# Scheduling of the down-projection accumulation inside the layer-0 convolutional FFN

A Trainium2 kernel in Tile, reviewed for correctness before it was run.

## The reference

~~~python
import math
import functools
import jax
import jax.numpy as jnp
from jax import lax
import numpy as np
D_MODEL = 1024
BATCH = 1
SEQ = 256
DEPTH = 2
GRID_W = 64
CTX_LEN = 256
N_EVEN = (DEPTH + 1) // 2
N_ODD = DEPTH // 2
EPS = 1e-6
GLA_HEADS = 4
GLA_DK = D_MODEL // 16
GLA_DV = D_MODEL // 8
GLA_RANK = 16
GLA_TAU = 16.0
GLA_CHUNK = 64
ML_HEADS = 4
ML_D = D_MODEL // 8
ML_CONV = 3
ML_CHUNK = 64
D_INNER = 2 * D_MODEL
SSD_HEADDIM = 64
SSD_HEADS = D_INNER // SSD_HEADDIM
SSD_GROUPS = 4
SSD_HPG = SSD_HEADS // SSD_GROUPS
SSD_STATE = 128
SSD_CONV = 3
SSD_CHUNK = 128
D_FF = 2816
FFN_CONV = 3
GLA_QK = GLA_HEADS * GLA_DK
GLA_V = GLA_HEADS * GLA_DV
ML_W = ML_HEADS * ML_D
EVEN_SIZES = (GLA_QK, GLA_QK, GLA_V, GLA_V, ML_W, ML_W, ML_W, ML_W, 4 * ML_HEADS)
EVEN_IN = sum(EVEN_SIZES)
SSD_BC = SSD_GROUPS * SSD_STATE
SSD_CONV_CH = D_INNER + 2 * SSD_BC
ODD_SIZES = (D_INNER, SSD_CONV_CH, 2 * SSD_HEADS)
ODD_IN = sum(ODD_SIZES)
kernel_name = 'hybrid_gla_mlstm_ssd_prefix_dit'
def _split(a, sizes):
    return jnp.split(a, [int(s) for s in np.cumsum(sizes)[:-1]], axis=-1)
def rmsnorm(x, g):
    xf = x.astype(jnp.float32)
    y = xf * lax.rsqrt(jnp.mean(xf * xf, axis=-1, keepdims=True) + EPS)
    return (y * g.astype(jnp.float32)).astype(x.dtype)
def modulate(x, g, shift, scale):
    return rmsnorm(x, g) * (1 + scale) + shift
def dwconv1d(x, w, b):
    k_w = w.shape[0]
    t = x.shape[1]
    pad = k_w // 2
    xp = jnp.pad(x, ((0, 0), (pad, pad), (0, 0)))
    return sum(xp[:, j:j + t] * w[j] for j in range(k_w)) + b
def dwconv2d_grid(x, w, b, rows):
    bsz, t, ch = x.shape
    y = lax.conv_general_dilated(x.reshape(bsz, rows, GRID_W, ch), w[:, :, None, :], (1, 1), 'SAME',
                                 dimension_numbers=('NHWC', 'HWIO', 'NHWC'), feature_group_count=ch)
    return y.reshape(bsz, t, ch) + b
def to_chunks(a, size):
    bsz, t = a.shape[:2]
    return jnp.moveaxis(a.reshape(bsz, t // size, size, *a.shape[2:]), 1, 0)
def from_chunks(a):
    a = jnp.moveaxis(a, 0, 1)
    return a.reshape(a.shape[0], a.shape[1] * a.shape[2], *a.shape[3:])
def gla_scan(q, k, v, log_a, s0, with_out):
    size = GLA_CHUNK
    tri = jnp.tril(jnp.ones((size, size), dtype=bool))[None, :, :, None, None]
    def step(s, inp):
        qc, kc, vc, lac = inp
        cum = jnp.cumsum(lac.astype(jnp.float32), axis=1)
        c_end = cum[:, -1]
        k_end = kc * jnp.exp(c_end[:, None] - cum)
        s_new = jnp.exp(c_end)[..., None] * s + jnp.einsum('bshk,bshv->bhkv', k_end, vc)
        if not with_out:
            return s_new, None
        rel = jnp.where(tri, cum[:, :, None] - cum[:, None, :], -jnp.inf)
        att = jnp.einsum('bthk,bshk,btshk->bhts', qc, kc, jnp.exp(rel))
        o = jnp.einsum('bhts,bshv->bthv', att, vc) + jnp.einsum('bthk,bhkv->bthv', qc * jnp.exp(cum), s)
        return s_new, o
    s, o = lax.scan(step, s0, tuple(to_chunks(a, size) for a in (q, k, v, log_a)))
    return (from_chunks(o) if with_out else None), s
def mlstm_scan(q, k, v, li, lf, state0, with_out):
    size = ML_CHUNK
    tri = jnp.tril(jnp.ones((size, size), dtype=bool))[None, :, :, None]
    def step(carry, inp):
        cmat, nvec, m = carry
        qc, kc, vc, lic, lfc = inp
        b = jnp.cumsum(lfc, axis=1)
        b_end = b[:, -1]
        w_end = b_end[:, None] - b + lic
        m_new = jnp.maximum(b_end + m, jnp.max(w_end, axis=1))
        decay = jnp.exp(b_end + m - m_new)
        ws = jnp.exp(w_end - m_new[:, None])
        c_new = decay[..., None, None] * cmat + jnp.einsum('bsh,bshk,bshv->bhkv', ws, kc, vc)
        n_new = decay[..., None] * nvec + jnp.einsum('bsh,bshk->bhk', ws, kc)
        if not with_out:
            return (c_new, n_new, m_new), None
        a_in = b + m[:, None]
        d_log = jnp.where(tri, b[:, :, None] - b[:, None, :] + lic[:, None, :], -jnp.inf)
        m_t = jnp.maximum(a_in, jnp.max(d_log, axis=2))
        dw = jnp.exp(d_log - m_t[:, :, None])
        aw = jnp.exp(a_in - m_t)
        sc = jnp.einsum('bthk,bshk->btsh', qc, kc) * dw
        num = aw[..., None] * jnp.einsum('bthk,bhkv->bthv', qc, cmat) + jnp.einsum('btsh,bshv->bthv', sc, vc)
        den = aw * jnp.einsum('bthk,bhk->bth', qc, nvec) + jnp.sum(sc, axis=2)
        h = num / jnp.maximum(jnp.abs(den), jnp.exp(-m_t))[..., None]
        return (c_new, n_new, m_new), h
    state, h = lax.scan(step, state0, tuple(to_chunks(a, size) for a in (q, k, v, li, lf)))
    return (from_chunks(h) if with_out else None), state
def ssd_scan(x, dt, bm, cm, s0, with_out, A):
    size = SSD_CHUNK
    tri = jnp.tril(jnp.ones((size, size), dtype=bool))[None, :, :, None, None]
    def step(s, inp):
        xc, dtc, bc, cc = inp
        cum = jnp.cumsum(dtc * A, axis=1)
        c_end = cum[:, -1]
        w_end = jnp.exp(c_end[:, None] - cum) * dtc
        s_new = jnp.exp(c_end)[..., None, None] * s + jnp.einsum('bsgh,bsgn,bsghp->bghpn', w_end, bc, xc)
        if not with_out:
            return s_new, None
        seg = jnp.where(tri, cum[:, :, None] - cum[:, None, :], -jnp.inf)
        cb = jnp.einsum('btgn,bsgn->btsg', cc, bc)
        w = jnp.exp(seg) * cb[..., None] * dtc[:, None]
        y = (jnp.einsum('btsgh,bsghp->btghp', w, xc)
             + jnp.exp(cum)[..., None] * jnp.einsum('btgn,bghpn->btghp', cc, s))
        return s_new, y
    s, y = lax.scan(step, s0, tuple(to_chunks(a, size) for a in (x, dt, bm, cm)))
    return (from_chunks(y) if with_out else None), s
def bidir_scan(scan_f, scan_b, ctx_f, lat_f, ctx_b, lat_b, init, ctx_out):
    def one_dir(scan_fn, ctx_args, lat_args):
        yc, s_ctx = scan_fn(*ctx_args, init, ctx_out)
        yl, _ = scan_fn(*lat_args, s_ctx, True)
        return yc, yl
    def rev(a):
        return jnp.flip(a, axis=1)
    yc_f, yl_f = one_dir(scan_f, ctx_f, lat_f)
    yc_b, yl_b = one_dir(scan_b, [rev(a) for a in ctx_b], [rev(a) for a in lat_b])
    yl = yl_f + rev(yl_b)
    yc = (yc_f + rev(yc_b)) if ctx_out else None
    return yc, yl
def even_features(h, w_in, a1, a2, ab, conv_w, conv_b, gate_b):
    bsz, t, _ = h.shape
    gq, gk, gv, gg, mq, mk, mv, mo, mg = _split(h @ w_in, EVEN_SIZES)
    log_a = [(jax.nn.log_sigmoid(((h @ a1[d]) @ a2[d] + ab[d]).astype(jnp.float32)) / GLA_TAU)
             .reshape(bsz, t, GLA_HEADS, GLA_DK) for d in range(2)]
    qk = jax.nn.silu(dwconv1d(jnp.concatenate([mq, mk], axis=-1), conv_w, conv_b))
    mq, mk = jnp.split(qk, 2, axis=-1)
    gates = (mg + gate_b).astype(jnp.float32).reshape(bsz, t, 4, ML_HEADS)
    return {
        'gla_q': gq.reshape(bsz, t, GLA_HEADS, GLA_DK) * GLA_DK ** -0.5,
        'gla_k': gk.reshape(bsz, t, GLA_HEADS, GLA_DK),
        'gla_v': gv.reshape(bsz, t, GLA_HEADS, GLA_DV),
        'gla_g': gg,
        'la_f': log_a[0], 'la_b': log_a[1],
        'ml_q': mq.reshape(bsz, t, ML_HEADS, ML_D),
        'ml_k': mk.reshape(bsz, t, ML_HEADS, ML_D) * ML_D ** -0.5,
        'ml_v': mv.reshape(bsz, t, ML_HEADS, ML_D),
        'ml_o': mo,
        'li_f': gates[:, :, 0], 'lf_f': jax.nn.log_sigmoid(gates[:, :, 1]),
        'li_b': gates[:, :, 2], 'lf_b': jax.nn.log_sigmoid(gates[:, :, 3]),
    }
def even_combine(f, o_gla, h_ml, gla_norm_g, ml_norm_g, w_out):
    bsz, t = o_gla.shape[:2]
    gla = rmsnorm(o_gla, gla_norm_g.reshape(GLA_HEADS, GLA_DV)).reshape(bsz, t, GLA_V) * jax.nn.silu(f['gla_g'])
    ml = jax.nn.sigmoid(f['ml_o']).reshape(bsz, t, ML_HEADS, ML_D) * h_ml
    ml = rmsnorm(ml, ml_norm_g.reshape(ML_HEADS, ML_D)).reshape(bsz, t, ML_W)
    return jnp.concatenate([gla, ml], axis=-1).astype(w_out.dtype) @ w_out
def even_mixer(hc, hl, w_in, a1, a2, ab, conv_w, conv_b, gate_b, gla_norm_g, ml_norm_g, w_out, ctx_out):
    fc = even_features(hc, w_in, a1, a2, ab, conv_w, conv_b, gate_b)
    fl = even_features(hl, w_in, a1, a2, ab, conv_w, conv_b, gate_b)
    bsz = hl.shape[0]
    def g_args(f, d):
        return (f['gla_q'], f['gla_k'], f['gla_v'], f['la_' + d])
    gla_init = jnp.zeros((bsz, GLA_HEADS, GLA_DK, GLA_DV), jnp.float32)
    oc_gla, ol_gla = bidir_scan(gla_scan, gla_scan, g_args(fc, 'f'), g_args(fl, 'f'),
                                g_args(fc, 'b'), g_args(fl, 'b'), gla_init, ctx_out)
    def m_args(f, d):
        return (f['ml_q'], f['ml_k'], f['ml_v'], f['li_' + d], f['lf_' + d])
    ml_init = (jnp.zeros((bsz, ML_HEADS, ML_D, ML_D), jnp.float32),
               jnp.zeros((bsz, ML_HEADS, ML_D), jnp.float32),
               jnp.zeros((bsz, ML_HEADS), jnp.float32))
    hc_ml, hl_ml = bidir_scan(mlstm_scan, mlstm_scan, m_args(fc, 'f'), m_args(fl, 'f'),
                              m_args(fc, 'b'), m_args(fl, 'b'), ml_init, ctx_out)
    yl = even_combine(fl, ol_gla, hl_ml, gla_norm_g, ml_norm_g, w_out)
    yc = even_combine(fc, oc_gla, hc_ml, gla_norm_g, ml_norm_g, w_out) if ctx_out else None
    return yc, yl
def odd_features(h, w_in, conv_w, conv_b, dt_bias):
    bsz, t, _ = h.shape
    z, xbc, dt = _split(h @ w_in, ODD_SIZES)
    xs, bm, cm = _split(jax.nn.silu(dwconv1d(xbc, conv_w, conv_b)), (D_INNER, SSD_BC, SSD_BC))
    dt = jax.nn.softplus(dt.astype(jnp.float32).reshape(bsz, t, 2, SSD_HEADS) + dt_bias.astype(jnp.float32))
    dt = dt.reshape(bsz, t, 2, SSD_GROUPS, SSD_HPG)
    return {
        'z': z,
        'x': xs.reshape(bsz, t, SSD_GROUPS, SSD_HPG, SSD_HEADDIM),
        'b': bm.reshape(bsz, t, SSD_GROUPS, SSD_STATE),
        'c': cm.reshape(bsz, t, SSD_GROUPS, SSD_STATE),
        'dt_f': dt[:, :, 0], 'dt_b': dt[:, :, 1],
    }
def odd_mixer(hc, hl, w_in, conv_w, conv_b, dt_bias, a_log, d_skip, norm_g, w_out, ctx_out):
    fc = odd_features(hc, w_in, conv_w, conv_b, dt_bias)
    fl = odd_features(hl, w_in, conv_w, conv_b, dt_bias)
    bsz = hl.shape[0]
    A = -jnp.exp(a_log.astype(jnp.float32)).reshape(2, SSD_GROUPS, SSD_HPG)
    scan_f = functools.partial(ssd_scan, A=A[0])
    scan_b = functools.partial(ssd_scan, A=A[1])
    def s_args(f, d):
        return (f['x'], f['dt_' + d], f['b'], f['c'])
    init = jnp.zeros((bsz, SSD_GROUPS, SSD_HPG, SSD_HEADDIM, SSD_STATE), jnp.float32)
    yc, yl = bidir_scan(scan_f, scan_b, s_args(fc, 'f'), s_args(fl, 'f'),
                        s_args(fc, 'b'), s_args(fl, 'b'), init, ctx_out)
    def combine(f, y):
        b_, t_ = y.shape[:2]
        y = (y + d_skip.reshape(SSD_GROUPS, SSD_HPG)[..., None] * f['x']).reshape(b_, t_, D_INNER)
        y = (y * jax.nn.silu(f['z'])).reshape(b_, t_, SSD_GROUPS, D_INNER // SSD_GROUPS)
        y = rmsnorm(y, norm_g.reshape(SSD_GROUPS, D_INNER // SSD_GROUPS)).reshape(b_, t_, D_INNER)
        return y.astype(w_out.dtype) @ w_out
    return (combine(fc, yc) if ctx_out else None), combine(fl, yl)
def conv_ffn(h, w_up, conv_w, conv_b, w_down, rows):
    u = h @ w_up
    if rows is None:
        u = dwconv1d(u, conv_w[1], conv_b)
    else:
        u = dwconv2d_grid(u, conv_w, conv_b, rows)
    a, g = jnp.split(u, 2, axis=-1)
    return (jax.nn.silu(g) * a) @ w_down
def setup_inputs(seed: int = 0) -> dict:
    key = jax.random.key(seed)
    ks = list(jax.random.split(key, 40))
    f32 = jnp.float32
    def nrm(shape, scale):
        return scale * jax.random.normal(ks.pop(), shape, f32)
    def gain(shape):
        return 1.0 + 0.05 * jax.random.normal(ks.pop(), shape, f32)
    gate_base = jnp.concatenate([jnp.zeros((ML_HEADS,), f32), jnp.linspace(3.0, 6.0, ML_HEADS, dtype=f32)] * 2)
    dt0 = jnp.exp(jax.random.uniform(ks.pop(), (N_ODD, 2, SSD_HEADS), f32, math.log(1e-3), math.log(1e-1)))
    return {
        'x': nrm((BATCH, SEQ, D_MODEL), 1.0),
        'c': nrm((BATCH, D_MODEL), 1.0),
        'ctx': nrm((BATCH, CTX_LEN, D_MODEL), 1.0),
        'c_ctx': nrm((D_MODEL,), 1.0),
        'mod_w': nrm((DEPTH, D_MODEL, 6 * D_MODEL), 0.5 * D_MODEL ** -0.5),
        'mod_b': nrm((DEPTH, 6 * D_MODEL), 0.02),
        'norm_mix_g': gain((DEPTH, D_MODEL)),
        'norm_ffn_g': gain((DEPTH, D_MODEL)),
        'final_norm_g': gain((D_MODEL,)),
        'ffn_w_up': nrm((DEPTH, D_MODEL, 2 * D_FF), D_MODEL ** -0.5),
        'ffn_conv_w': nrm((DEPTH, FFN_CONV, FFN_CONV, 2 * D_FF), 1.0 / FFN_CONV),
        'ffn_conv_b': nrm((DEPTH, 2 * D_FF), 0.02),
        'ffn_w_down': nrm((DEPTH, D_FF, D_MODEL), D_FF ** -0.5),
        'even_w_in': nrm((N_EVEN, D_MODEL, EVEN_IN), D_MODEL ** -0.5),
        'gla_a1': nrm((N_EVEN, 2, D_MODEL, GLA_RANK), D_MODEL ** -0.5),
        'gla_a2': nrm((N_EVEN, 2, GLA_RANK, GLA_QK), GLA_RANK ** -0.5),
        'gla_ab': nrm((N_EVEN, 2, GLA_QK), 0.1),
        'ml_conv_w': nrm((N_EVEN, ML_CONV, 2 * ML_W), ML_CONV ** -0.5),
        'ml_conv_b': nrm((N_EVEN, 2 * ML_W), 0.02),
        'ml_gate_b': gate_base[None] + nrm((N_EVEN, 4 * ML_HEADS), 0.1),
        'gla_norm_g': gain((N_EVEN, GLA_V)),
        'ml_norm_g': gain((N_EVEN, ML_W)),
        'even_w_out': nrm((N_EVEN, GLA_V + ML_W, D_MODEL), (GLA_V + ML_W) ** -0.5),
        'ssd_w_in': nrm((N_ODD, D_MODEL, ODD_IN), D_MODEL ** -0.5),
        'ssd_conv_w': nrm((N_ODD, SSD_CONV, SSD_CONV_CH), SSD_CONV ** -0.5),
        'ssd_conv_b': nrm((N_ODD, SSD_CONV_CH), 0.02),
        'ssd_dt_bias': dt0 + jnp.log(-jnp.expm1(-dt0)),
        'ssd_a_log': jnp.log(jax.random.uniform(ks.pop(), (N_ODD, 2, SSD_HEADS), f32, 1.0, 16.0)),
        'ssd_d': gain((N_ODD, SSD_HEADS)),
        'ssd_norm_g': gain((N_ODD, D_INNER)),
        'ssd_w_out': nrm((N_ODD, D_INNER, D_MODEL), D_INNER ** -0.5),
    }
def reference(x, c, ctx, c_ctx, mod_w, mod_b, norm_mix_g, norm_ffn_g, final_norm_g,
              ffn_w_up, ffn_conv_w, ffn_conv_b, ffn_w_down,
              even_w_in, gla_a1, gla_a2, gla_ab, ml_conv_w, ml_conv_b, ml_gate_b,
              gla_norm_g, ml_norm_g, even_w_out,
              ssd_w_in, ssd_conv_w, ssd_conv_b, ssd_dt_bias, ssd_a_log, ssd_d, ssd_norm_g, ssd_w_out):
    rows = x.shape[1] // GRID_W
    xl, xc = x, ctx
    for layer in range(DEPTH):
        last = layer == DEPTH - 1
        mod_l = (jax.nn.silu(c) @ mod_w[layer] + mod_b[layer])[:, None, :]
        mod_c = (jax.nn.silu(c_ctx) @ mod_w[layer] + mod_b[layer])[None, None, :]
        sh1l, sc1l, g1l, sh2l, sc2l, g2l = jnp.split(mod_l, 6, axis=-1)
        sh1c, sc1c, g1c, sh2c, sc2c, g2c = jnp.split(mod_c, 6, axis=-1)
        hl = modulate(xl, norm_mix_g[layer], sh1l, sc1l)
        hc = modulate(xc, norm_mix_g[layer], sh1c, sc1c)
        if layer % 2 == 0:
            e = layer // 2
            yc, yl = even_mixer(hc, hl, even_w_in[e], gla_a1[e], gla_a2[e], gla_ab[e], ml_conv_w[e], ml_conv_b[e],
                                ml_gate_b[e], gla_norm_g[e], ml_norm_g[e], even_w_out[e], not last)
        else:
            o = layer // 2
            yc, yl = odd_mixer(hc, hl, ssd_w_in[o], ssd_conv_w[o], ssd_conv_b[o], ssd_dt_bias[o], ssd_a_log[o],
                               ssd_d[o], ssd_norm_g[o], ssd_w_out[o], not last)
        xl = xl + g1l * yl
        hl = modulate(xl, norm_ffn_g[layer], sh2l, sc2l)
        xl = xl + g2l * conv_ffn(hl, ffn_w_up[layer], ffn_conv_w[layer], ffn_conv_b[layer], ffn_w_down[layer], rows)
        if not last:
            xc = xc + g1c * yc
            hc = modulate(xc, norm_ffn_g[layer], sh2c, sc2c)
            xc = xc + g2c * conv_ffn(hc, ffn_w_up[layer], ffn_conv_w[layer], ffn_conv_b[layer], ffn_w_down[layer], None)
    return rmsnorm(xl, final_norm_g)
_drawn_inputs = setup_inputs
def setup_inputs(seed=0):
    import zlib
    import numpy as np
    out = dict(_drawn_inputs(seed))
    spreads = {}
    factors = {'norm_ffn_g': 3.27,
     'ffn_conv_b': 7.961,
     'gla_ab': 8.0,
     'ml_conv_b': 8.0,
     'gla_norm_g': 7.941,
     'ml_norm_g': 4.625,
     'ssd_conv_b': 7.176,
     'ssd_d': 7.175,
     'ssd_norm_g': 3.942}
    for name, (base, spread) in spreads.items():
        noise = np.random.default_rng([zlib.crc32(name.encode()), seed]).standard_normal(out[name].shape)
        drawn = base * np.exp(spread * noise) if base else spread * noise
        out[name] = jnp.asarray(drawn.astype(out[name].dtype))
    for name, factor in factors.items():
        out[name] = (out[name] * factor).astype(out[name].dtype)
    return out
~~~

## The kernel before

This version deadlocked:

~~~text
DeadlockException: Deadlock detected!
Tile gps_729_4064 (needed by I-4069, InstMatmult from kernel.py::137) is waiting for a slot of tag 'g' of pool 'psg' (bufs=4); all of that tag's slots are held by gps_718_3999, gps_719_4000, gps_720_4001, gps_721_4002.
Tile mps_764_4318 (needed by I-4323, InstMatmult from kernel.py::137) is waiting for a slot of tag 'm' of pool 'psm' (bufs=3); all of that tag's slots are held by mps_732_4093, mps_745_4176, mps_748_4205.
Tile raw_816_4809 (needed by I-4810, InstDMACopy from kernel.py::114) is waiting for a slot of tag 'raw' of pool 'ur' (bufs=2); all of that tag's slots are held by raw_768_4348, raw_807_4745.
Tile raw_791_4591 (needed by I-4592, InstDMACopy from kernel.py::114) is waiting for a slot of tag 'raw' of pool 'rawp' (bufs=2); all of that tag's slots are held by raw_775_4410, raw_784_4521.
Tile wh_782_4493 (needed by I-4495, InstActivation from kernel.py::127) is waiting for a slot of tag 'wh' of pool 'wp' (bufs=4); all of that tag's slots are held by wh_714_3967, wh_755_4230, wh_769_4350, wh_776_4412.
If the tiles on a line above must be live at the same time, raise bufs= for their tag or give some of them another tag.
  line 1150, in kernel: with tile.TileContext(nc) as tc:
~~~

Parts that the change does not touch are left out, as marked.

~~~python
from contextlib import ExitStack
import numpy as np
import concourse.bass as bass
import concourse.tile as tile
from concourse import mybir
from concourse._compat import with_exitstack
F32 = mybir.dt.float32
F32R = mybir.dt.float32r
I32 = mybir.dt.int32
AF = mybir.ActivationFunctionType
ALU = mybir.AluOpType
AX = mybir.AxisListType
P = 128
D = 1024
KD = 8
TL = 256
T = 512
SEGS = ((0, 0, 256), (1, 256, 512))
EPS = 1e-6
PARTS = ((0, 0, 0, 256, 0, 0), (0, 1, 128, 256, 0, 256), (1, 0, 0, 128, 384, 0), (1, 1, 0, 256, 256, 128))
NEG = -1e30
ONACT = ((0, 0), (1, 1))
FF = 22
# ... lines 24 to 32 left out
NPRM = _n
NFC = 44 * 10
class Ctx:
    pass
DBG = None
@with_exitstack
def block_kernel(ctx: ExitStack, tc: tile.TileContext, A: dict, out: bass.AP):
    nc = tc.nc
    PSUM = bass.MemoryType.PSUM
# ... lines 42 to 45 left out
    cp = ctx.enter_context(tc.tile_pool(name="cp", bufs=1))
    xp = ctx.enter_context(tc.tile_pool(name="xp", bufs=1))
    hp = ctx.enter_context(tc.tile_pool(name="hp", bufs=1))
    rawp = ctx.enter_context(tc.tile_pool(name="rawp", bufs=2))
    wp = ctx.enter_context(tc.tile_pool(name="wp", bufs=4))
    np_ = ctx.enter_context(tc.tile_pool(name="np_", bufs=2))
    psg = ctx.enter_context(tc.tile_pool(name="psg", bufs=4, space=PSUM))
    psm = ctx.enter_context(tc.tile_pool(name="psm", bufs=3, space=PSUM))
    psv = ctx.enter_context(tc.tile_pool(name="psv", bufs=1, space=PSUM))
    drp = ctx.enter_context(tc.tile_pool(name="drp", bufs=2, space=bass.MemoryType.DRAM))
# ... lines 56 to 59 left out
    def t2(shape=(P, T), dt=F32):
        return np_.tile(list(shape), dt, tag="t2", name=nm("t2"), bufs=6)
    def gps():
        return psg.tile([P, 512], F32, tag="g", name=nm("gps"))
    def vps():
        return psv.tile([P, 512], F32, tag="v", name=nm("vps"))
    def mps():
        return psm.tile([P, 512], F32, tag="m", name=nm("mps"))
    def load(src, shape, dt=F32, eng=None):
        n = nm("c")
        t = cp.tile(shape, dt, tag=n, name=n)
# ... lines 71 to 74 left out
    xT = [xp.tile([P, T], F32, tag=f"x{k}", name=f"x{k}") for k in range(KD)]
# ... lines 76 to 78 left out
    ones = cp.tile([P, 256], F32, tag="ones", name="ones")
    g.memset(ones, 1.0)
    def rsqrt(ss, scale, eps):
        n = ss.shape[-1]
        m, y, w = (np_.tile([P, 16], F32, tag=t, name=nm(t), bufs=2)[:, :n] for t in ("rm", "ry", "rw"))
# ... lines 84 to 91 left out
    def colsum(sq, c=0, ps=None):
        nt = sq.shape[-1] // P
        ps = vps() if ps is None else ps
        for t in range(nt):
            te.matmul(out=ps[:, c + t:c + t + P], lhsT=sq[:, t * P:(t + 1) * P], rhs=ones[:, :P], start=True, stop=True)
# ... lines 97 to 103 left out
    class Stream:
# ... lines 105 to 109 left out
        def load(self, d):
            if self.rawi != d:
                w = min(16, self.n - d * 16) * P
                self.raw = self.pool.tile([P, 2048], F32, tag="raw", name=nm("raw"))
                nc.sync.dma_start(out=self.raw[:, :w if d else 1024], in_=self.src[d, :, :w if d else 1024])
                self.rawi = d
                if self.fill and d >= self.skip and (d - self.skip) % self.every == 0:
                    self.fill.pop(0)()
        def split(self, u):
# ... lines 119 to 123 left out
            hi = wp.tile([P, 1024], F32R, tag="wh", name=nm("wh"))
            lo = wp.tile([P, 1024], F32R, tag="wl", name=nm("wl"))
# ... lines 126 to 135 left out
    def mm3(ps, lhi, llo, rhi, rlo, first, last):
        te.matmul(out=ps, lhsT=lhi, rhs=rhi, start=first, stop=False)
        te.matmul(out=ps, lhsT=llo, rhs=rhi, start=False, stop=False)
        te.matmul(out=ps, lhsT=lhi, rhs=rlo, start=False, stop=last)
    def gemm_f(st, b0, nk, acts, c0=0, c1=T, bank=gps, ks=None):
        ps = bank()[:, :c1 - c0]
        for k in range(nk) if ks is None else ks:
            hi, lo, c = st.get(b0 + k)
            ah, al = acts(k)
            mm3(ps, hi[:, c:c + P], lo[:, c:c + P], ah[:, c0:c1], al[:, c0:c1], k == 0, k == nk - 1)
        return ps
    def gemm_k(st, b0, nk, acts, spans, pss=None, ks=None):
        n = len(spans)
        pss = [gps()[:, :c1 - c0] for c0, c1 in spans] if pss is None else pss
        for k in range(nk) if ks is None else ks:
            for i, span in enumerate(spans):
                if span is None:
                    continue
                c0, c1 = span
                hi, lo, c = st.get(b0 + n * k + i)
                ah, al = acts(k)
                mm3(pss[i], hi[:, c:c + P], lo[:, c:c + P], ah[:, c0:c1], al[:, c0:c1], k == 0, k == nk - 1)
        return pss
    def gemm_t(st, b0, nk, acts, tiles):
        pss = [gps() for _ in tiles]
        for k in range(nk):
            hi, lo, c = st.get(b0 + 4 * k)
            ah, al = acts(k)
            for ps, t in zip(pss, tiles):
                sl = slice(t * P, (t + 1) * P)
                te.matmul(out=ps, lhsT=ah[:, sl], rhs=hi[:, c:c + 512], start=k == 0, stop=False)
                te.matmul(out=ps, lhsT=ah[:, sl], rhs=lo[:, c:c + 512], start=False, stop=False)
                te.matmul(out=ps, lhsT=al[:, sl], rhs=hi[:, c:c + 512], start=False, stop=k == nk - 1)
        return pss
    spad = cp.tile([P, KD, 32], F32, tag="spad", name="spad")
    g.memset(spad, 0.0)
    cth = cp.tile([P, 16], F32, tag="cth", name="cth")
# ... lines 173 to 176 left out
    comps = [[cp.tile([P, KD, 2], F32, tag=f"mod{l}_{i}", name=f"mod{l}_{i}") for i in range(6)] for l in range(2)]
    def mod_chunk(l, j, pool=rawp, psa=vps, tag="raw", n=2, bufs=None):
        ps = psa()
        w = KD // n
        for i in range(n):
            raw = pool.tile([P, w * 512], F32, tag=tag, name=nm("rawm"), bufs=bufs)
# ... lines 183 to 188 left out
    def mod_part(q, pool, psa):
        ps = psa()[:, :256]
        raw = pool.tile([P, 2048], F32, tag="raw", name=nm("rawm"))
# ... lines 192 to 196 left out
    def mod_out(l, c, n, ps, psa):
# ... lines 198 to 207 left out
        if i in (1, 4):
            v.scalar_tensor_tensor(out=dst, in0=dst, scalar=1.0, in1=col("nmg" if i == 1 else "nfg", l * 8 + k), op0=ALU.add, op1=ALU.mult)
    accs = np_.tile([P, T], F32, tag="acc", name="acc", bufs=1)
    class Norm:
# ... lines 212 to 215 left out
        def add(self, k):
            sq = t2((P, self.n)) if k else self.acc
            s.activation(out=sq, in_=xT[k][:, self.c], func=AF.Square)
            if 0 < k < KD - 1:
                v.tensor_tensor(out=self.acc, in0=self.acc, in1=sq, op=ALU.add)
            if k == KD - 1:
                ps = vps()
                self.most = np_.tile([P, 4], F32, tag="most", name=nm("most"))[:, :self.n // P]
# ... lines 224 to 227 left out
        def row(self):
            r = np_.tile([P, T], F32, tag="rstd", name=nm("rstd"), bufs=1)[:, :self.n]
            spread(self.cols(), r)
            return r
    def norm_mod(l, comp_sh, comp_sc, segs, r, between=lambda k, acts: None, tiles=None):
        c0, c1 = segs[0][1], segs[-1][2]
        hs = [] if tiles is None else tiles
        sh, sc = comps[l][comp_sh], comps[l][comp_sc]
        acts = lambda k: hs[k]
# ... lines 237 to 251 left out
    def htiles(k):
        return (hp.tile([P, T], F32R, tag=f"hh{k}", name=nm("hh")), hp.tile([P, T], F32R, tag=f"hl{k}", name=nm("hl")))
# ... lines 254 to 263 left out
    E = Ctx()
# ... lines 265 to 272 left out
    with tc.tile_pool(name="stp", bufs=6) as stp:
# ... lines 274 to 285 left out
        def start(k, acts):
            if k in (2, 4, 6):
                parts(k // 2)
            if 0 < k < 7:
                gemm_k(W0, 0, KD, acts, [(0, T)] * 4, pss0, (k - 1,))
        acts = norm_mod(0, 0, 1, SEGS, r, start)
    fill0 = [lambda j=j: mod_chunk(0, j) for j in (4, 5, 8, 9, 6, 7)]
# ... lines 293 to 323 left out
def even_mixer(E, st, acts, pss0, then):
# ... lines 325 to 327 left out
    W = E.W0
    W.fill, W.every, W.skip = E.fill0, 1, 2
    ep = st.enter_context(tc.tile_pool(name="ep", bufs=1))
    sp = st.enter_context(tc.tile_pool(name="sp", bufs=2))
    def T_(shape, tag, dt=F32, bufs=None, pool=None):
        return (pool or ep).tile(shape, dt, tag=tag, name=nm(tag), bufs=bufs or (2 if pool is sp else 1))
    def cl(n, shape, dt=F32):
        t = ep.tile(shape, dt, tag="c_" + n, name="c_" + n)
# ... lines 336 to 343 left out
    hblk = cl("hblk", [P, 256])
    pss0 = E.gemm_k(W, 0, KD, acts, [(0, T)] * 4, pss0, range(6, KD))
    Gs = T_([P, T], "mk0")
    s.activation(out=Gs, in_=pss0[0], func=AF.Identity, bias=pc("gateb"))
# ... lines 348 to 352 left out
    LF = T_([64, T], "mk1")
# ... lines 354 to 357 left out
    LA = []
# ... lines 359 to 376 left out
    CF, CR = [], []
    for j in range(2):
        for d in range(2):
            t = LA[j][d]
            c = T_([P, T], f"cum{d}{j}")
            for _, a, e in SEGS:
                o, i = (c[:, a:e], t[:, a:e]) if d == 0 else (c[:, a:e][:, ::-1], t[:, a:e][:, ::-1])
                v.tensor_tensor_scan(out=o, data0=ones, data1=i, initial=0.0, op0=ALU.mult, op1=ALU.add)
            (CF, CR)[d].append(c)
    LI = Gs[0:64, :]
    M_ = T_([64, T], "mk2")
    B_ = T_([64, T], "mk3")
# ... lines 389 to 399 left out
    PR = T_([64, T], "mq0")
    AW = T_([64, T], "mq1")
    v.tensor_tensor(out=PR, in0=B_, in1=M_, op=ALU.subtract)
    RQ = T_([P, T], "mq2")
# ... lines 404 to 410 left out
    prd = E.drp.tile([8, 768], F32, tag="prd", name="prd", bufs=1)
# ... lines 412 to 425 left out
    RQT = T_([P, 4, P], "RQT")
# ... lines 427 to 434 left out
    s.copy(out=wsT.rearrange("p a d h -> p a (d h)"), in_=pt)
    def conv_silu(b0, ti, out):
        ps = E.gemm_f(W, b0, KD, acts)
        w = lambda i: pc("mcw", 3 * ti + i)
        y = E.t2()
# ... lines 440 to 450 left out
    for j in range(2):
# ... lines 452 to 469 left out
        for n in range(8):
# ... lines 471 to 473 left out
            EX = T_([P, 2, T], "b4", pool=sp, bufs=4)
# ... lines 475 to 491 left out
            Q, K = EX[:, 0, :], EX[:, 1, :]
            if n < 7:
                scores(Q, K, masked(n))
            else:
                scores(Q, K, lambda par, pp: s.copy(out=off[par], in_=pp), 1)
        if j == 1:
            for t, ps in enumerate(E.gemm_t(W, 168, KD, acts, range(4))):
                s.copy(out=mvh[:, t, :, 0:128], in_=ps.rearrange("p (h n) -> p h n", n=P))
        KE = E.t2((P, 2, 256))
# ... lines 501 to 503 left out
        QI = E.t2((P, 2, 256))
# ... lines 505 to 513 left out
        KT = E.t2((P, 4, P))
# ... lines 515 to 519 left out
        S = E.t2((P, 2, 256))
        v.tensor_tensor(out=S, in0=pst, in1=hblk.unsqueeze(1).to_broadcast([P, 2, 256]), op=ALU.mult)
        og = T_([P, 2, 2, 2, P], "b4", pool=sp, bufs=4)
        for sg in range(2):
            po = mps().rearrange("p (t h n) -> p t h n", t=2, h=2)
            for tt in range(2):
                t = 2 * sg + tt
                for par in range(2):
                    hc = slice((2 * j + par) * P, (2 * j + par + 1) * P)
                    mm = [(att[par][:, t, :], gv[:, t, hc]), (off[par][:, t, :], gv[:, t ^ 1, hc])]
                    if sg == 1:
                        mm += [(QI[:, d, tt * P:(tt + 1) * P], S[:, d, par * P:(par + 1) * P]) for d in range(2)]
                    for i, (l, r) in enumerate(mm):
                        te.matmul(out=po[:, tt, par, :], lhsT=l, rhs=r, start=i == 0, stop=i == len(mm) - 1)
            sq = E.t2()
            ss = T_([P, 4], "ss", pool=sp)
            s.activation(out=sq, in_=po.rearrange("p t h n -> p (t h n)"), func=AF.Square)
            v.tensor_reduce(out=ss, in_=sq.rearrange("p (a n) -> p a n", n=P), axis=AX.X, op=ALU.add)
            ss = E.rsqrt(ss, 1.0 / P, EPS)
            v.tensor_tensor(out=og[:, sg].rearrange("p t h n -> p (t h) n"), in0=po.rearrange("p t h n -> p (t h) n"),
                            in1=ss.unsqueeze(2).to_broadcast([P, 4, P]), op=ALU.mult)
        for par in range(2):
            h = 2 * j + par
            pt = mps().rearrange("p (a b) -> p a b", b=P)
            for t in range(4):
                te.transpose(pt[:, t, :], og[:, t // 2, t % 2, par, :], ident)
            v.scalar_tensor_tensor(out=sgg[h], in0=pt.rearrange("p a b -> p (a b)"), scalar=hgn[:, h:h + 1], in1=sgg[h],
                                   op0=ALU.mult, op1=ALU.mult)
            dump(f"y{h}", sgg[h])
    QS = 0.25 * P ** -0.5
    hmp = [T_([P, 2, T], "qk", bufs=2) for _ in range(2)]
    hm = [hmp[h // 2][:, h % 2, :].rearrange("p (t n) -> p t n", n=P) for h in range(4)]
    def head(h):
        PB = T_([P, 2, T], "b4", pool=sp, bufs=4)
        qa = E.t2((P, 2, 256))
        for d in range(2):
            nc.scalar.dma_start(out=PB[:, d, :], in_=prd[4 * d + h:4 * d + h + 1, 0:T].to_broadcast([P, T]))
            nc.scalar.dma_start(out=qa[:, d, :], in_=prd[4 * d + h:4 * d + h + 1, T:].to_broadcast([P, 256]))
        pt = mps()[:, :256].rearrange("p (a b) -> p a b", b=P)
        for t in range(2):
            te.transpose(pt[:, t, :], mk[h][:, t * P:(t + 1) * P], ident)
        kt = E.t2((P, 2, P))
        s.activation(out=kt, in_=pt, func=AF.Copy, scale=QS)
        wv = [E.t2((P, 2, 129)) for _ in range(2)]
        for t in range(2):
            for d in range(2):
                v.tensor_scalar(out=wv[t][:, d, :], in0=mvh[:, t, h, :], scalar1=wsT[:, t, d, h:h + 1], scalar2=None, op0=ALU.mult)
        pc_ = mps()[:, :258]
        for t in range(2):
            te.matmul(out=pc_, lhsT=kt[:, t, :], rhs=wv[t].rearrange("p d n -> p (d n)"), start=t == 0, stop=t == 1)
        C = E.t2((P, 2, 129))
        s.copy(out=C.rearrange("p d n -> p (d n)"), in_=pc_)
        v.tensor_tensor(out=qa, in0=qa, in1=mq[h][:, 256:512].unsqueeze(1).to_broadcast([P, 2, 256]), op=ALU.mult)
        for sg in range(2):
            o = 256 * sg
            pS = mps().rearrange("p (a b) -> p a b", b=256)
            for t in range(2):
                te.matmul(out=pS[:, t, :], lhsT=mk[h][:, o + t * P:o + (t + 1) * P], rhs=mq[h][:, o:o + 256], start=True, stop=True)
            X = T_([P, 2, 384], "b4", pool=sp, bufs=4)
            for d, t, a, e, mc, xo in PARTS:
                v.scalar_tensor_tensor(out=X[:, d, xo:xo + e - a], in0=PB[:, d, o + a:o + e],
                                       scalar=RQT[:, 2 * sg + t, 32 * d + h:32 * d + h + 1],
                                       in1=tri[:, mc:mc + e - a], op0=ALU.add, op1=ALU.min)
            s.activation(out=X, in_=X, func=AF.Exp)
            for d, t, a, e, mc, xo in PARTS:
                v.scalar_tensor_tensor(out=X[:, d, xo:xo + e - a], in0=pS[:, t, a:e], scalar=QS, in1=X[:, d, xo:xo + e - a],
                                       op0=ALU.mult, op1=ALU.mult)
            for tt in range(2):
                po = mps()[:, :258].rearrange("p (d n) -> p d n", n=129)
                tk = 2 * sg + tt
                for d in range(2):
                    mm = [(X[:, d, xo + tt * P - a:xo + tt * P - a + P], mvh[:, 2 * sg + t, h, :])
                          for dd, t, a, e, mc, xo in PARTS if dd == d and a <= tt * P < e]
                    if sg == 1:
                        mm.append((qa[:, d, tt * P:(tt + 1) * P], C[:, d, :]))
                    for i, (l, r) in enumerate(mm):
                        te.matmul(out=po[:, d, :], lhsT=l, rhs=r, start=i == 0, stop=i == len(mm) - 1)
                dn = T_([P, 2], "dn", pool=sp)
                s.activation(out=dn, in_=po[:, :, 128], func=AF.Abs)
                fl = RQT[:, tk, 64:128].rearrange("p (d x) -> p d x", d=2)[:, :, h]
                v.tensor_tensor(out=dn, in0=dn, in1=fl, op=ALU.max)
                v.reciprocal(out=dn, in_=dn)
                tm = T_([P, P], "tm", pool=sp)
                s.activation(out=tm, in_=po[:, 0, 0:128], func=AF.Copy, scale=dn[:, 0:1])
                v.scalar_tensor_tensor(out=hm[h][:, tk, :], in0=po[:, 1, 0:128], scalar=dn[:, 1:2], in1=tm,
                                       op0=ALU.mult, op1=ALU.add)
    def finish(h):
        dump(f"hm{h}", hm[h])
        v.scalar_tensor_tensor(out=hm[h], in0=mo[:, :, h * P:(h + 1) * P], scalar=1.0, in1=hm[h], op0=ALU.add, op1=ALU.mult)
        sq = E.t2((P, 4, P))
        s.activation(out=sq, in_=hm[h], func=AF.Square)
        ss = T_([P, 4], "ssm", pool=sp)
        v.tensor_reduce(out=ss, in_=sq, axis=AX.X, op=ALU.add)
        ss = E.rsqrt(ss, 1.0 / P, 4 * EPS)
        v.tensor_tensor(out=hm[h], in0=hm[h], in1=ss.unsqueeze(2).to_broadcast([P, 4, P]), op=ALU.mult)
        h_, l_ = E.htiles(4 + h)
        pt = mps()
        for t in range(4):
            te.transpose(pt[:, t * P:(t + 1) * P], hm[h][:, t, :], ident)
        s.activation(out=h_, in_=pt, func=AF.Copy, scale=pc("mng", h))
        v.scalar_tensor_tensor(out=l_, in0=pt, scalar=pc("mng", h), in1=h_.bitcast(F32), op0=ALU.mult, op1=ALU.subtract)
        hh.append(h_)
        hl.append(l_)
    hh, hl = [], []
    def gates():
        for t, ps in enumerate(E.gemm_t(W, 200, KD, acts, range(4))):
            s.activation(out=mo[:, t, :], in_=ps, func=AF.Tanh, scale=0.5)
        for h in range(4):
            h_, l_ = E.htiles(h)
            s.activation(out=h_, in_=sgg[h], func=AF.Copy)
            v.tensor_tensor(out=l_, in0=sgg[h], in1=h_.bitcast(F32), op=ALU.subtract)
            hh.append(h_)
            hl.append(l_)
    mo = T_([P, 4, T], "ao")
    head(0)
    head(1)
    head(2)
    head(3)
    gates()
    E.mod_chunk(0, 10, sp, E.vps, "b4", 4, 4)
    finish(0)
    finish(1)
    finish(2)
    E.mod_chunk(0, 11, sp, E.vps, "b4", 4, 4)
    finish(3)
    for k in range(8):
        dump(f"m{k}", hh[k].bitcast(F32))
    WO = E.Stream(A["wout0"], 64)
    oa = lambda k: (hh[k], hl[k])
    for m, ps in enumerate(E.gemm_k(WO, 0, KD, oa, [(0, T)] * 4)):
        E.residual(0, 2, m, ps, SEGS)
        then(m)
    for m in range(4, KD):
        E.residual(0, 2, m, E.gemm_f(WO, 8 * m, KD, oa), SEGS)
        then(m)
class Conv:
    def __init__(self, E, st, l, n):
        self.E, self.n, self.lo = E, n, n - TL
        self.fp = st.enter_context(E.tc.tile_pool(name="fp", bufs=1))
        self.fs = st.enter_context(E.tc.tile_pool(name="fs", bufs=6))
        self.fcw = self.fp.tile([P, NFC], F32, tag="fcw", name=E.nm("fcw"))
        E.nc.scalar.dma_start(out=self.fcw, in_=E.A["fcw"][l])
    def centre(self, ps, ti):
        y = self.fs.tile([P, self.n], F32, tag="y", name=self.E.nm("y"))
        c = ti * 10
        self.E.s.activation(out=y, in_=ps, func=AF.Identity, scale=self.fcw[:, c + 4:c + 5], bias=self.fcw[:, c + 9:c + 10])
        return y, ps, ti
    def around(self, y, ps, ti):
        def stt(o, i, wi):
            self.E.v.scalar_tensor_tensor(out=o, in0=i, scalar=self.fcw[:, ti * 10 + wi:ti * 10 + wi + 1], in1=o, op0=ALU.mult, op1=ALU.add)
        if self.lo:
            stt(y[:, 1:256], ps[:, 0:255], 3)
            stt(y[:, 0:255], ps[:, 1:256], 5)
        yg, ug = (t[:, self.lo:].rearrange("p (r c) -> p r c", c=64) for t in (y, ps))
        for dy in (-1, 0, 1):
            for dx in (-1, 0, 1):
                if dy == dx == 0:
                    continue
                r0, r1, q0, q1 = max(0, -dy), 4 - max(0, dy), max(0, -dx), 64 - max(0, dx)
                stt(yg[:, r0:r1, q0:q1], ug[:, r0 + dy:r1 + dy, q0 + dx:q1 + dx], 3 * (dy + 1) + dx + 1)
        return y
    def tile(self, cg, ca, ep, part, slot, bufs=1):
        s, n = self.E.s, self.n
        yg = self.around(*cg)
        s.activation(out=yg, in_=yg, func=AF.Silu)
        part()
        ya = self.around(*ca)
        ep.tensor_tensor(out=ya, in0=ya, in1=yg, op=ALU.mult)
        h_ = self.fp.tile([P, n], F32R, tag=f"mh{slot}", name=self.E.nm("mh"), bufs=bufs)
        l_ = self.fp.tile([P, n], F32R, tag=f"ml{slot}", name=self.E.nm("ml"), bufs=bufs)
        s.activation(out=h_, in_=ya, func=AF.Copy)
        return (h_, l_), lambda: ep.tensor_tensor(out=l_, in0=ya, in1=h_.bitcast(F32), op=ALU.subtract)
def conv_ffn(E, st, acts, fill, then):
    v, g = E.v, E.g
    cv = Conv(E, st, 0, T)
    ur = st.enter_context(E.tc.tile_pool(name="ur", bufs=2))
    up = E.Stream(E.A["up0"], 44 * KD, fill, 1, 2, pool=ur, eng=lambda u: g)
    first = []
    per = FF // 2
    dn = E.Stream(E.A["dn0"], FF * KD, eng=lambda u: g if u * 8 % (per * KD) < per * 4 else v)
    LAG = 4
    def project(j):
        if j == 0:
            first.extend(E.gemm_k(up, 0, KD, acts, [(0, T)] * 4, [b() for b in (E.gps, E.mps, E.gps, E.mps)]))
        if 2 * j < len(first):
            pg, pa = first[2 * j:2 * j + 2]
        else:
            bg, ba = {per - 2: (E.mps, E.mps), per - 1: (E.mps, E.vps)}.get(j % per, (E.gps, E.mps))
            pg = E.gemm_f(up, 16 * j, KD, acts, 0, T, bg)
            pa = E.gemm_f(up, 16 * j + 8, KD, acts, 0, T, ba)
        return cv.centre(pg, FF + j), cv.centre(pa, j)
    for hf in range(2):
        hm = []
        b0 = hf * per * KD
        oa = lambda k: hm[k]
        pss, done = None, 0
        part = lambda: None
        nxt = project(hf * per)
        for jj in range(per):
            cg, ca = nxt
            if jj < per - 1:
                nxt = project(hf * per + jj + 1)
            ready = jj - 1 if jj == per - 2 else (jj - LAG) // 2 * 2
            if ready > done:
                pss = E.gemm_k(dn, b0, per, oa, [(0, T)] * 4, pss, range(done, ready))
                done = ready
            h, part = cv.tile(cg, ca, g, part, jj)
            hm.append(h)
        part()
        last = hf == 1
        for m, ps in enumerate(E.gemm_k(dn, b0, per, oa, [(0, T)] * 4, pss, range(done, per))):
            E.residual(0, 5, m, ps, SEGS)
            if last:
                then(m, SEGS)
        for m in range(4, KD - 2 if last else KD):
            E.residual(0, 5, m, E.gemm_f(dn, b0 + m * per, per, oa), SEGS)
            if last:
                then(m, SEGS)
    for sg in SEGS:
        for m in (KD - 2, KD - 1):
            E.residual(0, 5, m, E.gemm_f(dn, b0 + m * per, per, oa, sg[1], sg[2]), (sg,), sg[1])
            then(m, (sg,))
def last_ffn(E, st, acts, fill, out):
    nc, tc, A = E.nc, E.tc, E.A
    v, s, g, te = E.v, E.s, E.g, E.te
    nm = E.nm
    cv = Conv(E, st, 1, TL)
    ur = st.enter_context(tc.tile_pool(name="ur", bufs=2))
    lp = st.enter_context(tc.tile_pool(name="lp", bufs=1))
    up = E.Stream(A["up1"], 44 * KD, fill, 1, 3, pool=ur, eng=lambda u: g)
    dn = E.Stream(A["dn1"], FF * KD, eng=lambda u: g)
    LAG = 4
    fng = lp.tile([P, D], F32, tag="fng", name="fngr")
    nc.scalar.dma_start(out=fng, in_=A["fngr"].to_broadcast([P, D]))
    xt = lp.tile([P, 2, D], F32, tag="xt", name="xt")
    gate = lp.tile([P, D], F32, tag="gate", name="gate")
    acc = [E.gps() for _ in range(4)]
    def turn(k):
        for t in range(2):
            pt = E.vps()
            for a in range(4):
                te.transpose(pt[:, a * P:(a + 1) * P], E.xT[k + a][:, 256 + t * P:256 + (t + 1) * P], E.ident)
            s.copy(out=xt[:, t, k * P:(k + 4) * P], in_=pt)
    def gates(k):
        E.spread(E.comps[1][5][:, k:k + 4, 1], gate[:, k * P:(k + 4) * P])
    more = {2: lambda: turn(0), 4: lambda: turn(4), 11: lambda: gates(0), 13: lambda: gates(4)}
    def project(j):
        if j == 0:
            pg, pa = E.gemm_k(up, 0, KD, acts, [(256, T)] * 2, [E.mps()[:, :TL] for _ in range(2)])
        else:
            both = E.mps()
            pg = E.gemm_f(up, 16 * j, KD, acts, 256, T, lambda: both)
            pa = E.gemm_f(up, 16 * j + 8, KD, acts, 256, T, lambda: both[:, TL:])
        return cv.centre(pg, FF + j), cv.centre(pa, j)
    hm = []
    def down(k, ts=(0, 1), halves=(0, 1)):
        hi, lo, _ = dn.get(KD * k)
        h_, l_ = hm[k]
        for t in ts:
            sl = slice(t * P, (t + 1) * P)
            for hf in halves:
                ps, c = acc[2 * t + hf], slice(hf * 512, hf * 512 + 512)
                te.matmul(out=ps, lhsT=h_[:, sl], rhs=hi[:, c], start=k == 0, stop=False)
                te.matmul(out=ps, lhsT=h_[:, sl], rhs=lo[:, c], start=False, stop=False)
                te.matmul(out=ps, lhsT=l_[:, sl], rhs=hi[:, c], start=False, stop=k == FF - 1)
    part = lambda: None
    nxt = project(0)
    for j in range(FF):
        cg, ca = nxt
        if j < FF - 1:
            nxt = project(j + 1)
        if j >= LAG:
            down(j - LAG)
        if j in more:
            more[j]()
        h, part = cv.tile(cg, ca, v, part, "", LAG + 2)
        hm.append(h)
    part()
    ss = lp.tile([P, 4], F32, tag="ss", name="ss")
    def add(t, hf):
        c = slice(hf * 512, hf * 512 + 512)
        y = E.t2()
        v.tensor_tensor(out=y, in0=acc[2 * t + hf], in1=gate[:, c], op=ALU.mult)
        v.tensor_tensor(out=xt[:, t, c], in0=xt[:, t, c], in1=y, op=ALU.add)
        sq = E.t2()
        s.activation(out=sq, in_=xt[:, t, c], func=AF.Square, accum_out=ss[:, 2 * t + hf:2 * t + hf + 1])
        (g if hf == 0 else v).tensor_tensor(out=xt[:, t, c], in0=xt[:, t, c], in1=fng[:, c], op=ALU.mult)
    def norm(t):
        v.tensor_tensor(out=ss[:, 2 * t:2 * t + 1], in0=ss[:, 2 * t:2 * t + 1], in1=ss[:, 2 * t + 1:2 * t + 2], op=ALU.add)
        r = E.rsqrt(ss[:, 2 * t:2 * t + 1], 1.0 / D, EPS)
        for hf in range(2):
            y = xt[:, t, hf * 512:(hf + 1) * 512]
            if hf == 0:
                s.activation(out=y, in_=y, func=AF.Copy, scale=r)
            else:
                v.tensor_scalar(out=y, in0=y, scalar1=r, scalar2=None, op0=ALU.mult)
            nc.sync.dma_start(out=out[t, :, hf * 512:(hf + 1) * 512], in_=y)
    k0 = FF - LAG
    for k in range(k0, FF - 1):
        down(k, (0,))
    down(k0, (1,))
    down(FF - 1, (0,))
    add(0, 0)
    add(0, 1)
    for k in range(k0 + 1, FF):
        down(k, (1,), (0,))
    norm(0)
    add(1, 0)
    for k in range(k0 + 1, FF):
        down(k, (1,), (1,))
    add(1, 1)
    norm(1)
def odd_mixer(E, st, acts, then):
    nc, tc, A = E.nc, E.tc, E.A
    v, s, g, te = E.v, E.s, E.g, E.te
    pc, nm, mps, dump, ident, ones = E.pc, E.nm, E.mps, E.dump, E.ident, E.ones
    W = E.Stream(A["win1"], 41 * KD)
    op = st.enter_context(tc.tile_pool(name="op", bufs=1))
    sp = st.enter_context(tc.tile_pool(name="osp", bufs=2))
    def T_(shape, tag, bufs=None, pool=None):
        return (pool or op).tile(shape, F32, tag=tag, name=nm(tag), bufs=bufs or (2 if pool is sp else 1))
    tri = T_([P, 512], "tri")
    nc.scalar.dma_start(out=tri, in_=A["tri01"])
    pss = [E.gps() for _ in range(4)]
    W.ahead = 0
    E.gemm_k(W, 0, KD, acts, [(0, 256), (0, 256), None, (0, 256)], [p[:, 0:256] for p in pss])
    W.ahead = 1
    E.gemm_k(W, 0, KD, acts, [(256, T)] * 4, [p[:, 256:T] for p in pss])
    pss[2] = pss[2][:, 256:T]
    ps = pss[0]
    def conv_silu(b0, ti, out, c0):
        ps = pss[b0 // 8] if b0 < 32 else E.gemm_f(W, b0, KD, acts, c0, T)
        w = lambda i: pc("scw", 3 * ti + i)
        y = E.t2()[:, :T - c0]
        s.activation(out=y, in_=ps, func=AF.Identity, scale=w(1), bias=pc("scb", ti))
        E.conv_side(y, ps, w(0), w(2))
        th = E.t2()[:, :T - c0]
        s.activation(out=th, in_=y, func=AF.Tanh, scale=0.5)
        v.scalar_tensor_tensor(out=out, in0=th, scalar=1.0, in1=y, op0=ALU.add, op1=ALU.mult)
    btok = [T_([P, 2, P], f"bt{q}") for q in range(4)]
    cl, cbm = [], []
    def group(q):
        bb = E.t2()
        conv_silu(8 + 16 * q, 16 + q, bb, 0)
        pt = mps()[:, :256].rearrange("p (a b) -> p a b", b=P)
        for a in range(2):
            te.transpose(pt[:, a, :], bb[:, a * P:(a + 1) * P], ident)
        s.activation(out=btok[q], in_=pt, func=AF.Copy, scale=0.25)
        c = T_([P, 256], f"cl{q}")
        conv_silu(16 + 16 * q, 20 + q, c, 256)
        pcb = mps().rearrange("p (a b) -> p a b", b=256)
        for a in range(2):
            te.matmul(out=pcb[:, a, :], lhsT=bb[:, 256 + a * P:256 + (a + 1) * P], rhs=c, start=True, stop=True)
        cb = T_([P, 2, 384], f"cb{q}")
        for d, t, a, e, mc, xo in PARTS:
            v.scalar_tensor_tensor(out=cb[:, d, xo:xo + e - a], in0=pcb[:, t, a:e], scalar=0.125, in1=tri[:, mc:mc + e - a],
                                   op0=ALU.mult, op1=ALU.mult)
        g.tensor_scalar(out=c, in0=c, scalar1=0.5, scalar2=None, op0=ALU.mult)
        cl.append(c)
        cbm.append(cb)
    dt = T_([64, T], "dt")
    mg, ln, ln2, la = (T_([64, T], t, pool=sp) for t in ("CE", "CE", "R", "R"))
    b = pc("dtb")[0:64]
    s.activation(out=mg, in_=ps[0:64, :], func=AF.Abs, bias=b)
    v.tensor_scalar(out=dt, in0=ps[0:64, :], scalar1=b, scalar2=0.0, op0=ALU.add, op1=ALU.max)
    group(0)
    s.activation(out=mg, in_=mg, func=AF.Exp, scale=-1.0)
    s.activation(out=ln, in_=mg, func=AF.Ln, bias=1.0)
    v.tensor_scalar(out=ln2, in0=mg, scalar1=1.0, scalar2=-1.0, op0=ALU.add, op1=ALU.add)
    v.tensor_tensor(out=mg, in0=mg, in1=ln2, op=ALU.subtract)
    v.tensor_tensor(out=ln, in0=ln, in1=mg, op=ALU.add)
    v.tensor_tensor(out=dt, in0=dt, in1=ln, op=ALU.add)
    na = T_([64, 1], "na")
    s.activation(out=na, in_=pc("alog")[0:64], func=AF.Exp)
    v.tensor_scalar(out=la, in0=dt, scalar1=na, scalar2=-1.0, op0=ALU.mult, op1=ALU.mult)
    cum = T_([64, T], "cum")
    for _, a, e in SEGS:
        f, r = slice(0, 32), slice(32, 64)
        v.tensor_tensor_scan(out=cum[f, a:e], data0=ones[f, :], data1=la[f, a:e], initial=0.0, op0=ALU.mult, op1=ALU.add)
        v.tensor_tensor_scan(out=cum[r, a:e][:, ::-1], data0=ones[r, :], data1=la[r, a:e][:, ::-1], initial=0.0, op0=ALU.mult, op1=ALU.add)
    crd, erd = (E.drp.tile([64, 256], F32, tag=t, name=t, bufs=1) for t in ("crd", "erd"))
    ncum, ecum = T_([64, 256], "S", pool=sp), T_([64, 256], "S", pool=sp)
    v.tensor_scalar(out=ncum, in0=cum[:, 256:T], scalar1=-1.0, scalar2=None, op0=ALU.mult)
    nc.scalar.dma_start(out=crd, in_=ncum)
    s.activation(out=ecum, in_=cum[:, 256:T], func=AF.Exp)
    nc.scalar.dma_start(out=erd, in_=ecum)
# ... lines 906 to 941 left out
    Z = {}
    def tokens(i):
# ... lines 944 to 956 left out
        S = T_([P, 2, P], "S", pool=sp)
# ... lines 958 to 961 left out
    def decays(i):
        R = T_([P, 2, 2, TL], "R", pool=sp)
        for d in range(2):
            nc.sync.dma_start(out=R[:, d], in_=crd[32 * d + 2 * i:32 * d + 2 * i + 2, :].unsqueeze(0).to_broadcast([P, 2, TL]))
        G = T_([P, 2, 2, 384], "G", pool=sp)
        for d, t, a, e, mc, xo in PARTS:
            for h in range(2):
                c0 = 32 * d + 2 * i + h
                o, i_, b = G[:, d, h, xo:xo + e - a], R[:, d, h, a:e], tok[:, t, c0:c0 + 1]
                if (d, t) in ONACT:
                    s.activation(out=o, in_=i_, func=AF.Relu, bias=b)
                else:
                    v.tensor_scalar(out=o, in0=i_, scalar1=b, scalar2=0.0, op0=ALU.add, op1=ALU.max)
        s.activation(out=G, in_=G, func=AF.Exp, scale=-1.0)
        v.tensor_tensor(out=G, in0=G, in1=cbm[i // 4].unsqueeze(2).to_broadcast([P, 2, 2, 384]), op=ALU.mult)
        CE = T_([P, 2, TL], "CE", pool=sp)
# ... lines 978 to 980 left out
    def inter(i):
        xx, sz, xd, S, u = Z[i]
        G, CE = Z[i, 0]
# ... lines 984 to 989 left out
    def outputs(i):
        nonlocal psq
        xx, sz, xd, S, u = Z.pop(i)
        G, CE = Z.pop((i, 0))
# ... lines 994 to 1027 left out
    WO = E.Stream(A["wout1"], 128)
    oa = lambda k: hs[k]
    for m, ps in enumerate(E.gemm_k(WO, 0, 16, oa, [(0, TL)] * 4)):
        E.residual(1, 2, m, ps, SEGS[1:], 256)
        then(m)
    for m in range(4, KD):
        E.residual(1, 2, m, E.gemm_f(WO, 16 * m, 16, oa, 0, TL), SEGS[1:], 256)
        then(m)
def blocks_f(w, ms):
# ... lines 1037 to 1051 left out
def layout(inp):
    f = {k: np.asarray(a) for k, a in inp.items()}
    A = {}
# ... lines 1055 to 1092 left out
    G = np.zeros((D, P), np.float32)
# ... lines 1094 to 1107 left out
    for l in range(2):
        up = f["ffn_w_up"][l]
        nf = 2 if l == 0 else 1
        A[f"up{l}"] = pack(blocks_k(up, [m for j in range(nf) for m in (FF + j, j)]) + blocks_f(up, [m for j in range(nf, FF) for m in (FF + j, j)]))
        dn = f["ffn_w_down"][l]
        if l == 0:
            A["dn0"] = pack([b for w in (dn[:11 * P], dn[11 * P:]) for b in blocks_kf(w)])
        else:
            A["dn1"] = pack(blocks_k(dn, range(8)))
    w = f["ssd_w_in"][0]
    z, xs, b, c, dt = np.split(w, np.cumsum([2048, 2048, 512, 512]), axis=1)
# ... lines 1119 to 1142 left out
def kernel(**inputs):
# ... lines 1144 to 1147 left out
    A = {k[3:]: nc.dram_tensor(k, a.shape, mybir.dt.from_np(a.dtype), kind="ExternalInput").ap() for k, a in arrays.items()}
    out = nc.dram_tensor("out_0", (2, P, D), F32, kind="ExternalOutput").ap()
# ... lines 1150 to 1154 left out
~~~

## The change

The layer-0 FFN processes its 22 hidden tiles in two halves of 11 and multiplies each half by the down-projection weights. The change gives up accumulating the first four output tiles in small steps during the half. Each half now makes one early accumulation pass over the first eight hidden tiles, just after the last up-projection has been issued. The remaining three tiles and the other four outputs follow when the half is complete; the four `g` banks stay free for up-projections until the early pass.

~~~diff
--- before.py
+++ after.py
@@ -696,9 +696,8 @@
     up = E.Stream(E.A["up0"], 44 * KD, fill, 1, 2, pool=ur, eng=lambda u: g)
     first = []
     per = FF // 2
     dn = E.Stream(E.A["dn0"], FF * KD, eng=lambda u: g if u * 8 % (per * KD) < per * 4 else v)
-    LAG = 4
     def project(j):
         if j == 0:
             first.extend(E.gemm_k(up, 0, KD, acts, [(0, T)] * 4, [b() for b in (E.gps, E.mps, E.gps, E.mps)]))
         if 2 * j < len(first):
@@ -718,12 +717,11 @@
         for jj in range(per):
             cg, ca = nxt
             if jj < per - 1:
                 nxt = project(hf * per + jj + 1)
-            ready = jj - 1 if jj == per - 2 else (jj - LAG) // 2 * 2
-            if ready > done:
-                pss = E.gemm_k(dn, b0, per, oa, [(0, T)] * 4, pss, range(done, ready))
-                done = ready
+            if jj == per - 2:
+                done = jj - 1
+                pss = E.gemm_k(dn, b0, per, oa, [(0, T)] * 4, pss, range(done))
             h, part = cv.tile(cg, ca, g, part, jj)
             hm.append(h)
         part()
         last = hf == 1
~~~

## The check

The check is the build for the chip, then a run in the instruction-level simulator with its race detector on. The run must end, and the outputs must be finite and agree with the reference within bounds. The ways it can end:

A. it passes
B. a data race: two accesses to the same memory (SBUF, PSUM or DRAM) that nothing orders, a PSUM bank conflict among them
C. a semaphore race: a wait that different increments can meet, or an increment or clear that is not ordered with a wait and can change what the wait sees
D. deadlock or hang: instructions wait on each other for ever, whether the build finds the cycle, the simulator stops, or the run times out
E. NaN or inf turns up in an output or on the way
F. wrong values: finite, but they differ from the reference by more than the check allows
G. a read of memory that was never written or still holds another tile's data, or an access out of bounds
H. the build refuses the kernel: no space, an operand or instruction that the hardware rules do not allow, or a check of the builder such as low-precision accumulation
I. the chip stops the program with an error

## The review, before the run

**PSUM tag `g` (4 slots), the tag that stuck.** In the old code `ready` first exceeded `done` at `jj == 6`. The four accumulators `gps_718` to `gps_721` were taken there, and `project(8)` at `jj == 7` then asked for `gps_729`. The accumulators were not released until the end of the half.

In the new code the accumulators are taken at `jj == per - 2 = 9`, after `project(10)` of the half.
- The dictionary in `project` sends tile 9 to `(mps, mps)` and tile 10 to `(mps, vps)`, so no `g` request follows until the closing `gemm_f` calls.
- The last `g` up-projection is tile 8. `around` in `cv.tile` at `jj == 8` reads it for the last time, before the accumulators' first write.
- The peak is two live before `jj == 9` and four after. The `gemm_f` for `m = 4` gets a slot once `E.residual` has read accumulator 0.

**Tag `m` (3 slots).** At `jj == 8` the live tiles are pa8, pg9 and pa9, which is three. `tile(8)` releases pa8. At `jj == 9` they are pg9, pa9 and pg10, three again. Nothing allocates `m` before `tile(9)` and `tile(10)` release them.

**Tag `v` (1 slot), the place that deserves the least trust.** pa10 holds the only `v` bank through `tile(10)`, and `mod_chunk` defaults to `vps` when the `up` stream runs its `fill`. A fill during `project(10)` could be awkward.
- The name counters in the deadlock message settle this. `mps_732` to `mps_745` and `raw` 749 to `wh_755` leave room for a fill of about five names.
- `raw_768` followed directly by `wh_769` leaves none. The fills therefore end with load 10, inside `project(9)`, before pa10 is written.
- In the second half the list is empty, and `then` uses `vps` only after `tile(10)`.

**Weight slots `wh`/`wl` (4).** The names fit a one-unit prefetch. During the first half's down pass, up unit 22 is held for `project(11)`, and the current and next `dn` units make three. In the second half, `dn` unit 11 is held while `up` uses two, again three. `ur` keeps only the next up raw. In `rawp` the fill tiles all come before the `dn` raws in program order.

**Operands ready at the early pass.** At `jj == 9`, `hm` has nine entries and `range(done)` is 0 to 7. The low half `l_` of tile 7 is emitted by `part()` inside `tile(8)`. Tile 8's low half is still deferred, and it is correctly excluded. After the loop, `part()` emits tile 10's low half before `range(8, 11)`.

**Accumulation flags.** `first` is `k == 0` in the early pass and `last` is `k == 10` in the closing pass, into the same `pss`. Each k from 0 to 10 appears exactly once in each half. Each accumulator has a bank to itself. The Trainium skill's PSUM page says a starting matmul clears written bits over its whole bank, so a private bank keeps a paused group safe.

**Indices.** The early pass reads `dn` blocks `b0` to `b0 + 31`, the closing pass up to `b0 + 43`, and `m >= 4` starts at `b0 + 44`. This matches `blocks_kf` for each half.

**SBUF reuse.** `y` has six slots. The peak is five: two current, two next and one waiting for the deferred `part`. `mh{jj}` and `ml{jj}` are rewritten in the second half only after all first-half readers in program order.

**Names and scope.** `LAG` and `ready` have no remaining use in `conv_ffn`, and `last_ffn` defines its own `LAG`. `pss` and `done` are reset per half.

**Numerics and races.** The three-pass products and their order in k are unchanged. Tile generates the ordering between engines, and the change adds no manual synchronisation.

**Later code.** `last_ffn` holds four `g` banks but projects only into `m`. Its hidden tiles need about four of six slots. `odd_mixer` releases `pss[0]` before its first extra `gps`. Parts of `odd_mixer`, and `Stream.get` stepping back for the last two outputs, are not shown and carry the remaining risk.

Chances: A 85%, B 2%, C 1%, D 6%, E 1%, F 2%, G 1%, H 1%, I 1%.

Forecast: A

## The result

The version passed the check. It also gave the right result on a Trainium2 chip.

## Why

**The decisive place is tag `g`, and the earlier run pins it.** `psg` has four slots. In the old code `ready` first exceeds `done` at `jj == 6`, where it is 2. That trip runs `project(7)` first and then takes four accumulators in `gemm_k`. In code order the holders `gps_718` to `gps_721` come first.

The waiter `gps_729` comes after them. Seven names lie between 721 and 729. They fit one raw tile, two `wh`/`wl` pairs and the `mh`/`ml` of `tile(6)`. The next `gps()` in the code is then the gate bank of `project(8)`, issued in trip 7.

The holders are freed only by `E.residual` after the closing `gemm_k`. That pass reads the hidden tile 8, which needs the waiting bank. This is a closed cycle. The lines for `m`, `ur`, `rawp` and `wp` fit as consequences, since all five vanished when only the position and grouping of the early pass changed.

**Why the new order has no such cycle.** The test is now `if jj == per - 2`, which is trip 9. It stands after `nxt = project(hf * per + jj + 1)`, so `project(10)`, the last of the half, is already issued. Every up-projection bank of the half precedes that half's accumulators in the code.

The last `g` bank of an up-projection belongs to tile 8 and is read for the last time in `tile(8)`, one trip earlier. The next `g` request in the printed code is `gemm_f` for `m = 4`, after the residuals have read the accumulators.

A small slip here would be to leave the pass at trip 6, before `project(8)`. That is what the old run did, and it deadlocked. More slots were not available either. The pools take 4 + 3 + 1 banks of 2 KiB, and the Trainium skill's PSUM page gives eight banks per partition.

**Tags `m` and `v`.** In trip 8 `m` holds pa8, pg9 and pa9. In trip 9 it holds pg9, pa9 and pg10, which is again three of three. pa10 takes the only `v` bank through `(E.mps, E.vps)`. A `mod_chunk` fill also takes `v` by default.

The old names suggest that no fill falls there. `mps_764` fits pg10, and `raw_768` is followed directly by `wh_769`, with no name minted between them. This is a reading of names. That a fill at that place would deadlock is not run.

**Operands of the early pass.** `done = jj - 1` is 8, so `range(done)` reads tiles 0 to 7. The low half of a tile is written by the deferred `part()`, which runs inside the next `cv.tile`, or after the loop for the last tile. At trip 9 the low half of tile 7 has been emitted by `tile(8)`, and that of tile 8 has not. With `done = jj` the pass would read `ml8` before its write in code order. That slip is not run.

**Accumulation.** The early pass sets `start` only at `k == 0`, and the closing pass runs `range(done, per)`, 8 to 10, with `stop` at `k == nk - 1`. Each k appears once, in rising order, as before. Each `gps()` tile is `[P, 512]` in F32, a whole bank, so no other group's start can clear the paused group's bits.

**Weights.** The early pass reads blocks `b0` to `b0 + 31`, the closing one `b0 + 32` to `b0 + 43`, and `m = 4` begins at `b0 + 44`. With `b0` 0 or 88, both halves start on a unit of eight blocks.

**Not settled.** The four `wh` slots, the length of `fill` and the stepping inside `Stream.get` rest on the passing run and not on a full count. The run also does not show whether trip 7 or 8 would have served, nor what the change costs or gains in time.

## On a chip

By the Trainium skill's PSUM page, an accumulation group whose written bits were cleared by another group gives wrong numbers and no error on the chip, so only a comparison against a reference catches it. That comparison was made and came out right on a Trainium2 chip. By the code each paused accumulator fills its own bank.

## The review in hindsight

The forecast was right. The step that decided it was placing the old accumulators at `jj == 6`, before the `g` request of `project(8)`, and the new ones at `jj == 9`, "after `project(10)` of the half". Counting the three `m` slots in trips 8 and 9, and tracing the deferred `part()` to justify `range(done)`, closed the next two risks.

One argument was looser than its conclusion. The review says the dictionary "sends tile 9 to `(mps, mps)` and tile 10 to `(mps, vps)`, so no `g` request follows". Both of those projections come before the accumulators in the code, so position alone keeps any up-projection of the half from asking for `g` after the accumulators. The dictionary mainly lets the accumulators start without waiting for tiles 9 and 10 to release `g` banks.

The use of tile name counters to place the last fill was a sound way to get at something the loop text does not state, and it was rightly kept as the least trusted place.

## What to carry to other kernels

When a long-lived PSUM accumulator shares a tag with short-lived banks, write down the code position of its first write and of its release, and list every request for that tag between the two. If such a request feeds the work that must finish before the release, and the accumulators fill the tag, the build deadlocks, as the earlier version did. Moving the accumulators behind the last such request removes that cycle without more banks, but the other tags still have to be counted. Then check that the moved pass does not read operands whose deferred write comes later in the code.
